# A change to a kernel

A Trainium2 kernel in raw Bass. Each change is traced through the code before it is run; then its result is given, and at the end why.

## The inputs

From the reference program:

~~~python
D_MODEL = 1024
BATCH = 1
SEQ = 2048
DEPTH = 1
DEC_BATCH = 1
DEC_SEQ = 32
PAST_LEN = 4096
CHUNK = 64
Q_BLOCK = 128
D_MIX = D_MODEL
RET_HEADS = 4
RET_DK = D_MIX // 2 // RET_HEADS
RET_DV = RET_DK
RET_WIDTH = RET_HEADS * RET_DV
DIFF_HEADS = 4
DIFF_DV = (D_MIX - RET_WIDTH) // DIFF_HEADS
DIFF_DK = DIFF_DV // 2
DIFF_WIDTH = DIFF_HEADS * DIFF_DV
IN_WIDTHS = (RET_HEADS * RET_DK, RET_HEADS * RET_DK, RET_WIDTH, RET_WIDTH,
             2 * DIFF_HEADS * DIFF_DK, 2 * DIFF_HEADS * DIFF_DK, DIFF_WIDTH)
D_IN = sum(IN_WIDTHS)
D_FF = 4 * D_MODEL
ROPE_THETA = 10000.0
NORM_EPS = 1e-6
SUBLN_EPS = 1e-5
NEG_INF = -1e30
kernel_name = 'hybrid_retention_diffattn_stream_step'
_drawn_inputs = setup_inputs
def setup_inputs(seed: int = 0) -> dict:
    key = jax.random.key(seed)
    ks = jax.random.split(key, 20)
    f32 = jnp.float32
    def gain(k, n):
        return 1.0 + 0.02 * jax.random.normal(k, (DEPTH, n), f32)
    return {
        'x_prompt': jax.random.normal(ks[0], (BATCH, SEQ, D_MODEL), f32),
        'x_sample': jax.random.normal(ks[1], (DEC_BATCH, DEC_SEQ, D_MODEL), f32),
        'cache_diff_k': jax.random.normal(ks[2], (DEPTH, DEC_BATCH, PAST_LEN, 2 * DIFF_HEADS, DIFF_DK), f32),
        'cache_diff_v': jax.random.normal(ks[3], (DEPTH, DEC_BATCH, PAST_LEN, DIFF_HEADS, DIFF_DV), f32),
        'state_ret': 0.5 * jax.random.normal(ks[4], (DEPTH, DEC_BATCH, RET_HEADS, RET_DK, RET_DV), f32),
        'norm_mix_pre': gain(ks[5], D_MODEL),
        'norm_mix_post': gain(ks[6], D_MODEL),
        'w_in': jax.random.normal(ks[7], (DEPTH, D_MODEL, D_IN), f32) * D_MODEL ** -0.5,
        'diff_subln': gain(ks[8], DIFF_DV),
        'lambda_q1': 0.1 * jax.random.normal(ks[9], (DEPTH, DIFF_DK), f32),
        'lambda_k1': 0.1 * jax.random.normal(ks[10], (DEPTH, DIFF_DK), f32),
        'lambda_q2': 0.1 * jax.random.normal(ks[11], (DEPTH, DIFF_DK), f32),
        'lambda_k2': 0.1 * jax.random.normal(ks[12], (DEPTH, DIFF_DK), f32),
        'w_out': jax.random.normal(ks[13], (DEPTH, D_MIX, D_MODEL), f32) * D_MIX ** -0.5,
        'norm_ffn_pre': gain(ks[14], D_MODEL),
        'norm_ffn_post': gain(ks[15], D_MODEL),
        'w_up': jax.random.normal(ks[16], (DEPTH, D_MODEL, D_FF), f32) * D_MODEL ** -0.5,
        'w_down': jax.random.normal(ks[17], (DEPTH, D_FF, D_MODEL), f32) * D_FF ** -0.5,
    }
def setup_inputs(seed=0):
    import zlib
    import numpy as np
    out = dict(_drawn_inputs(seed))
    spreads = {}
    factors = {'norm_mix_post': 3.687,
     'diff_subln': 4.524,
     'lambda_q1': 6.06,
     'lambda_k1': 8.0,
     'norm_ffn_pre': 13.34,
     'norm_ffn_post': 51.794,
     'lambda_q2': 8.0,
     'lambda_k2': 22.197}
    for name, (base, spread) in spreads.items():
        noise = np.random.default_rng([zlib.crc32(name.encode()), seed]).standard_normal(out[name].shape)
        drawn = base * np.exp(spread * noise) if base else spread * noise
        out[name] = __import__('jax').numpy.asarray(drawn.astype(out[name].dtype))
    for name, factor in factors.items():
        out[name] = (out[name] * factor).astype(out[name].dtype)
    return out
~~~

## The kernel

This version passes the check below. Parts that the changes do not touch are left out, as marked.

~~~python
import concourse.bass as bass
from concourse import mybir
from contextlib import ExitStack, contextmanager
import itertools
F32 = mybir.dt.float32
F32R = mybir.dt.float32r
BF16 = mybir.dt.bfloat16
ALU = mybir.AluOpType
ACT = mybir.ActivationFunctionType
AX = mybir.AxisListType
P = 128
CHUNK = 64
RET_HEADS = 4
DIFF_HEADS = 4
HD = 128
DK = 64
NORM_EPS = 1e-6
# ... lines 18 to 20 left out
N = 512
@contextmanager
def phase(nc, *more):
    before = nc.snapshot_sems()
# ... lines 25 to 30 left out
class Kept:
    def __init__(self, nc, tiles):
        self.ident = nc.alloc_sbuf_tensor("kept_ident", [P, P], F32)
        self.rstd_x = nc.alloc_sbuf_tensor("kept_rstd_x", [P, tiles + 1], F32)
        self.half = self.rstd_x[:, tiles:tiles + 1]
class Stage:
    pass
class Prep:
    def __init__(self, nc, ctx, tag, banks, d_model, rows, junk=None, in_place=False, depth=2):
        def sb(name, shape, dt=F32):
            return ctx.enter_context(nc.sbuf_tensor(f"{tag}_{name}", shape, dt))
        def sem(name):
            return nc.alloc_semaphore(f"{tag}_{name}")
        self.nc, self.d, self.kt = nc, d_model, d_model // P
        self.banks = banks
# ... lines 46 to 49 left out
        self.junk = sb("junk", [P, d_model], BF16) if junk is None else junk
# ... lines 51 to 53 left out
        self.half = sb("half", [P, 1])
        self.hi, self.lo = rows
        self.s_x = [sem(f"x_loaded{u}") for u in range(depth)]
        self.s_gain = sem("gain_loaded")
        self.s_ss = sem("sumsq")
        self.s_ms = sem("meansq")
        self.s_half = sem("half_set")
# ... lines 61 to 63 left out
        self.s_hi = sem("hT_hi")
        self.s_lo = sem("hT_lo")
    def load(self, sp, src, u, t1=None, rows=P):
        if t1 is not None:
            sp.wait_ge(self.s_xT, t1 - 2)
        sp.dma_start(self.x[u][0:rows, :], src).then_inc(self.s_x[u], 16)
    def act_meansq(self, act, u, n, t1):
        act.wait_ge(self.s_x[u], 16 * n)
        self.nc.scalar.activation(self.junk[:], self.x[u][:], ACT.Square,
                                  accum_out=self.ss[u][:]).then_inc(self.s_ss, 1)
        act.wait_ge(self.s_ss, t1)
        self.nc.scalar.activation(self.ms[u][:], self.ss[u][:], ACT.Copy, scale=1.0 / self.d,
                                  bias=NORM_EPS).then_inc(self.s_ms, 1)
# ... lines 77 to 79 left out
    def pool_rstd(self, pool, u, t1):
        pool.wait_ge(self.s_ms, t1)
        self.nc.gpsimd.tensor_tensor(out=self.rstd[u][:], in0=self.ms[u][:], in1=self.half[:],
                                     op=ALU.pow).then_inc(self.s_rstd, 1)
    def dve_xn(self, dve, u, t1):
        dve.wait_ge(self.s_rstd, t1)
        self.nc.vector.scalar_tensor_tensor(out=self.xn[u][:], in0=self.x[u][:], scalar=self.rstd[u][:],
                                            in1=self.gain[:], op0=ALU.mult,
                                            op1=ALU.mult).then_inc(self.s_xn, 1)
    def pe_transpose(self, pe, ident, t1, u=0, pair=0):
        pe.wait_ge(self.s_xn, t1)
        for k in range(self.kt):
            last = self.nc.tensor.transpose(self.banks[2 * pair + k // 4][:, (k % 4) * P:(k % 4 + 1) * P],
                                            self.xn[u][:, k * P:(k + 1) * P], ident)
        last.then_inc(self.s_xT, 1)
    def view(self, b, n):
        return self.banks[b][:, :].rearrange("p (k n) -> p k n", k=4)[:, :, 0:n]
    def act_hi(self, act, u, t1, n=P, pair=0):
        act.wait_ge(self.s_xT, t1)
        for b in range(2):
            self.nc.scalar.activation(self.hi[u][:, 4 * b:4 * b + 4, :], self.view(2 * pair + b, n),
                                      ACT.Copy).then_inc(self.s_hi, 1)
    def dve_lo(self, dve, u, t1, n=P, pair=0):
        for b in range(2):
            dve.wait_ge(self.s_hi, 2 * t1 - 1 + b)
            self.nc.vector.tensor_tensor(out=self.lo[u][:, 4 * b:4 * b + 4, :], in0=self.view(2 * pair + b, n),
                                         in1=self.hi[u][:, 4 * b:4 * b + 4, :].bitcast(F32),
                                         op=ALU.subtract).then_inc(self.s_lo, 1)
class Weights:
    def __init__(self, nc, ctx, tag, chunks, kt, staged=True, inner=None, like=None):
        def sb(name, shape, dt=F32, of=ctx):
            return of.enter_context(nc.sbuf_tensor(f"{tag}_{name}", shape, dt))
        def sem(name):
            return nc.alloc_semaphore(f"{tag}_{name}")
        self.nc, self.kt = nc, kt
# ... lines 115 to 126 left out
            both = [[sb(f"w{n}{c}", [P, kt, N], F32R, home[c]) for n in ("hi", "lo")] for c in range(chunks)]
            self.hi, self.lo = zip(*both)
        self.pieces = [(c, k) for c in range(chunks) for k in range(0, kt, self.deep)]
        self.s_raw = [sem(f"raw_loaded{i}") for i in range(len(self.stage))]
        self.s_hi = sem("w_hi")
        self.s_lo = sem("w_lo")
    def some(self, only):
        return list(enumerate(self.pieces))[only or slice(None)]
    def load(self, sp, w_kpn, col0, only=None):
        b = len(self.stage)
        for i, (c, k) in self.some(only):
            if i >= b:
                sp.wait_ge(self.s_lo, i - b + 1)
            sp.dma_start(self.stage[i % b], w_kpn[k:k + self.deep, :, col0 + c * N:col0 + (c + 1) * N]
                         .rearrange("k p n -> p k n")).then_inc(self.s_raw[i % b], 16)
    def act_hi(self, act, only=None):
        b = len(self.stage)
        for i, (c, k) in self.some(only):
            act.wait_ge(self.s_raw[i % b], 16 * (i // b + 1))
            self.nc.scalar.activation(self.hi[c][:, k:k + self.deep, :], self.stage[i % b],
                                      ACT.Copy).then_inc(self.s_hi, 1)
    def dve_lo(self, dve, only=None):
        b = len(self.stage)
        for i, (c, k) in self.some(only):
            dve.wait_ge(self.s_hi, i + 1)
# ... lines 152 to 162 stand in the diff
                last = self.nc.tensor.matmul(out, l[:, k, :], r[:, k, :], start=(k == 0 and q == 0),
                                             stop=(k == kt - 1 and q == 2))
        return last
def tiles(eng, pairs, body, first=0):
    with eng.Fori(first, pairs) as j:
        for u in range(2):
            body(2 * j + u, j + 1, u)
def following(t, n, u):
    return (t + 1, n, 1) if u == 0 else (t + 1, n + 1, 0)
def rope_views(z, heads, half):
    v = z.rearrange("p (h a d) -> p h a d", a=2, d=half)
    return v, v[:, :, ::-1, :]
def retention_stage(nc, hold, ctx, banks, keep, shared, seq, dec, x_p, x_s, gain, w_in, rope_tab, ret_tab, ident_d, state_in, turn_scratch,
                    ret_scratch, retT_scratch, rows_scratch, state_p, state_s):
    nt = seq // P
    ntile = nt + 1
    def sb(name, shape, dt=F32):
# ... lines 180 to 190 stand in the diff
    small = sb("small", [P, 12])
    qn, kn = sb("qn", [P, N]), sb("kn", [P, N])
    kg, vn = sb("kg", [P, N]), sb("vn", [P, N])
    gate, osc = sb("gate", [P, N]), sb("osc", [P, N])
    qkT = [sb("qT", [P, N]), sb("kT", [P, N])]
    (qT, kT), aT = qkT, sb("aT", [P, N])
    ro = [sb(f"ro{u}", [P, N]) for u in range(2)]
    state = [sb("state", [P, N]), sb("state_dec", [P, N])]
    ssr, msr, rsr = sb("ssr", [P, 4]), sb("msr", [P, 4]), sb("rsr", [P, 4])
    half4 = sb("half4", [P, 4])
    s_ident, s_small, s_decay, s_state = (sem("identity_loaded"), sem("factors_loaded"), sem("decay_loaded"),
                                          sem("state_loaded"))
    s_rope = [sem(f"rope_loaded{u}") for u in range(2)]
    s_z = sem("z_ready")
    s_ropeq = sem("rope_terms")
    s_qk = sem("qk_rotated")
    s_kg = sem("k_scaled")
    s_block = sem("qk_blocks_transposed")
    s_put = [[sem(f"{x}T_stored{u}") for u in range(2)] for x in "qk"]
    s_got = [[sem(f"{x}T_loaded{u}") for u in range(2)] for x in "qk"]
    s_v = sem("v_copied")
    s_g = sem("gate_ready")
    s_sc = sem("scores_ready")
    s_a = sem("scores_decayed")
    s_o = sem("o_ready")
    s_st = sem("state_terms")
    s_S = sem("state_ready")
    s_osc = sem("o_scaled")
    s_ssr = sem("o_sumsq")
    s_msr = sem("o_meansq")
    s_rsr = sem("o_rstd")
    s_ro, s_turn = sem("ret_out"), sem("ret_out_turned")
    s_out = [sem(f"ret_stored{u}") for u in range(2)]
    s_fin = sem("states_stored")
    s_rows = sem("split_rows_stored")
    xv = x_p[0].rearrange("(n p) d -> n p d", p=P)
    wv = w_in.rearrange("(k p) n -> k p n", p=P)
    rv = rope_tab.rearrange("(n p) c -> n p c", p=P)
    ov = ret_scratch.rearrange("(n p) c -> n p c", p=P)
    ovT = retT_scratch.rearrange("n (c j) (a i) -> n a j c i", j=32, i=32)
    put_v = turn_scratch.rearrange("u x (c j) (a i) -> u x a j c i", j=32, i=32)
    got_v = turn_scratch.rearrange("u x (h p) t -> u x p h t", p=P)
    log2 = [1.0 - 2.0 ** (-5.0 - h) for h in range(RET_HEADS)]
    def sync(sp):
        pre.load(sp, xv[0], 0)
# ... lines 236 to 262 stand in the diff
        def get(t, n, u, x, first=False):
            sp.wait_ge(s_put[x][u], 64 * n)
# ... lines 265 to 284 stand in the diff
        sp.wait_ge(s_ropeq, 2 * nt - 2)
        sp.dma_start(rope[0][:], rv[nt][:, 0:192]).then_inc(s_rope[0], 16)
        store_rows(nt - 2)
        yield "last rows asked for"
        store(nt - 1, 0, 0)
        turned(nt - 1, nt // 2, 1)
        store_rows(nt - 1)
        turned(nt, nt // 2 + 1, 0)
        store(nt, 0, 1)
        yield "last whole tile stored"
        sp.wait_ge(s_ro, nt + 1)
        sp.dma_start(ov[nt], ro[0][:]).then_inc(s_out[0], 16)
        sp.wait_ge(s_S, nt + 2)
        sp.dma_start(state_p.rearrange("h d v -> d h v"),
                     state[0][:].rearrange("d (h v) -> d h v", h=4)).then_inc(s_fin, 16)
        sp.dma_start(state_s.rearrange("h d v -> d h v"),
                     state[1][:].rearrange("d (h v) -> d h v", h=4)).then_inc(s_fin, 16)
        yield "everything stored"
        sp.wait_ge(s_fin, 32)
        sp.wait_ge(s_rows, 32 * nt)
        sp.wait_ge(s_out[0], 64 * (nt // 2 + 1) + 16)
        sp.wait_ge(s_out[1], 64 * (nt // 2 + 1))
    def gpsimd(pool):
        pre.pool_setup(pool)
        nc.gpsimd.memset(half4[:], -0.5).then_inc(pre.s_half, 1)
        pool.wait_ge(pre.s_half, 2)
# ... lines 311 to 351 stand in the diff
                next_weights[0](act)
            act.wait_ge(s_z, 4 * t + 4)
            nc.scalar.activation(gate[:], Z[1][:], ACT.Silu).then_inc(s_g, 1)
            if last:
                next_weights[1](act)
# ... lines 357 to 416 stand in the diff
                                    in0=O[:].rearrange("p (h d) -> p h d", h=4),
                                    in1=small[:, 0:4].unsqueeze(2).to_broadcast([P, 4, P]),
                                    op=ALU.mult).then_inc(s_osc, 1)
            dve.wait_ge(s_st, t + 1)
            for h in range(4):
                hs = slice(h * P, (h + 1) * P)
                last = nc.vector.scalar_tensor_tensor(out=S[:, hs], in0=S[:, hs],
                                                      scalar=float(log2[h] ** length), in1=QT[:, hs],
                                                      op0=ALU.mult, op1=ALU.add)
            last.then_inc(s_S, 1)
            dve.wait_ge(s_g, t + 1)
            dve.wait_ge(s_rsr, t + 1)
            for h in range(4):
                hs = slice(h * P, (h + 1) * P)
                last = nc.vector.scalar_tensor_tensor(out=ro[u][:, hs], in0=osc[:, hs],
                                                      scalar=rsr[:, h:h + 1], in1=gate[:, hs],
                                                      op0=ALU.mult, op1=ALU.mult)
            last.then_inc(s_ro, 1)
# ... lines 435 to 461 stand in the diff
                last = nc.tensor.matmul(SC[:, h * P:(h + 1) * P], kT[:, h * P:(h + 1) * P],
                                        qT[:, h * P:(h + 1) * P], start=True, stop=True)
            last.then_inc(s_sc, 1)
            pe.wait_ge(s_kg, t + 1)
            pe.wait_ge(s_v, t + 1)
            for h in range(4):
                hs = slice(h * P, (h + 1) * P)
                last = nc.tensor.matmul(QT[:, hs], kg[:, hs], vn[:, hs],
                                        start=True, stop=True)
            last.then_inc(s_st, 1)
            pe.wait_ge(s_a, t + 1)
            for h in range(4):
                hs = slice(h * P, (h + 1) * P)
                nc.tensor.matmul(O[:, hs], qT[:, hs], S[:, hs], start=True, stop=False)
# ... lines 476 to 483 stand in the diff
    me.sync, me.gpsimd, me.scalar, me.vector, me.tensor = sync, gpsimd, scalar, vector, tensor
    me.s_put, me.wt, me.s_z, me.s_xn, me.s_rows, me.s_v, me.s_g, me.s_osc = s_put, wt, s_z, pre.s_xn, s_rows, s_v, s_g, s_osc
    return me
def diff_projection_stage(nc, ctx, banks, keep, shared, before_it, seq, past, dec, rows_scratch, w_in, rope_tab, qT_scratch, kT_scratch,
                          k_p, v_p, k_s, v_s, cache_k, cache_v, subln, lambdas, mixd_scratch):
    nt = seq // P
# ... lines 490 to 495 left out
    def sb(name, shape, dt=F32):
        return ctx.enter_context(nc.sbuf_tensor(f"dp_{name}", shape, dt))
    def sem(name):
        return nc.alloc_semaphore(f"dp_{name}")
    me = Stage()
    Z, TD, SO, SQ = banks[0:3], banks[5:7], banks[7], (banks[7], banks[3])
    s_rows, s_half = [sem(f"split_rows_loaded{u}") for u in range(2)], sem("half_set")
    wt = Weights(nc, ctx, "dpw", 3, 8, like=before_it.wt)
    rope, rope_a, rope_b = shared.rope, shared.rope_a, shared.rope_b
# ... lines 505 to 512 stand in the diff
    turned = [sb(f"{n}_turned", [P, N]) for n in ("q", "k")]
    Sd = [Sall[:, g * keys:(g + 1) * keys] for g in range(2)]
    KTc, AT, vlate = wt.raw, wt.raw[0], wt.raw[1]
    vst = [vlate[:, i, :] for i in range(4)] + [k[:] for k in kst]
    junk, half = sb("junk", [P, HD], BF16), sb("half", [P, 1])
    qTd = sb("qTd", [P, 4, dec])
    lam = shared.lam[:].rearrange("p (a d) -> p a d", a=4)
# ... lines 520 to 523 left out
    osc, mixd = sb("osc", [P, HD]), sb("mixd", [P, HD])
    s_const = sem("constants_loaded")
    s_rope = [sem(f"rope_loaded{u}") for u in range(2)]
    s_z = sem("z_ready")
    s_ropeq = sem("rope_terms")
    s_qk = sem("qk_rotated")
    s_v = sem("v_copied")
# ... lines 531 to 543 left out
    wv = w_in.rearrange("(k p) n -> k p n", p=P)
    rv = rope_tab.rearrange("(n p) c -> n p c", p=P)
# ... lines 546 to 575 left out
    def sync(sp, earlier):
# ... lines 577 to 618 left out
        for j in jobs:
            u, n = ring(j)
            m = rows(j)
            for s in range(3):
# ... lines 623 to 636 left out
                if s == 1 and j == nt:
                    sp.wait_ge(s_turned[0], 64)
                    sp.wait_ge(s_turned[1], 64)
                    sp.wait_ge(s_qk, 2 * nt + 1)
                    sp.dma_start(keep.kn[:].rearrange("p (h t) -> p h t", h=4), first_v[1]).then_inc(keep.s_first, 16)
                if s == 1:
                    sp.wait_ge(s_qk, 2 * j + 2)
# ... lines 644 to 647 left out
                if s == 2:
                    sp.wait_ge(s_v, j + 1)
# ... lines 650 to 657 left out
    def gpsimd(pool):
        def load_rows(j):
            u = j % 2
            if j >= 2:
                pool.wait_ge(s_z, 3 * (j - 2) + 3)
            else:
                pool.wait_ge(before_it.s_z, 4 * nt + 4)
                pool.wait_ge(before_it.s_xn, nt + 1)
                pool.wait_ge(before_it.s_rows, 32 * nt)
            for i, part in enumerate((rows_h[u], rows_l[u])):
                nc.gpsimd.dma_start(part[:].rearrange("p k n -> p (k n)"),
                                    rows_scratch[i, j - 1]).then_inc(s_rows[u], 16)
        load_rows(1)
        nc.gpsimd.memset(half[:], -0.5).then_inc(s_half, 1)
        pool.wait_ge(s_half, 1)
        for j in jobs:
            u, n = ring(j)
            m = rows(j)
            if n >= 2:
                pool.wait_ge(s_out[u], 32 * (n - 1))
            if j == 2:
                pool.wait_ge(d_tr, 1)
            for i in range(2):
                if j >= 3:
                    pool.wait_ge(s_turn, 2 * (j - 3) + i + 1)
                pool.wait_ge(s_ropeq, 2 * j + 1 + i)
                nc.gpsimd.tensor_tensor(out=qk[u][i][0:m, :], in0=rope_a[i][0:m, :], in1=rope_b[i][0:m, :],
                                        op=ALU.add).then_inc(s_qk, 1)
            if j and slot_of(j, 0) <= A0 + nch - 3 < slot_of(j, 3):
                pool.wait_ge(d_av, nch - 4)
                nc.gpsimd.memset(AT[:, (nch - 1) % 4, 0:P], 0.0).then_inc(d_zero, 1)
            if j and slot_of(j, 0) <= A0 + nch + 1 < slot_of(j, 3):
                pool.wait_ge(d_mo, 1)
                nc.gpsimd.tensor_tensor(out=ro[:], in0=mo[:], in1=half[:], op=ALU.pow).then_inc(d_ro, 1)
            if j + 2 <= nt:
                load_rows(j + 2)
    def first_weights_hi(act):
        act.wait_ge(before_it.s_z, 4 * nt + 1)
        wt.act_hi(act, slice(0, 4))
    def second_weights_hi(act):
        act.wait_ge(before_it.s_z, 4 * nt + 2)
        wt.act_hi(act, slice(4, 8))
    def first_weights_lo(dve):
        wt.dve_lo(dve, slice(0, 4))
    def second_weights_lo(dve):
        wt.dve_lo(dve, slice(4, 8))
    def scalar(act):
        def decode(slot):
            if slot == 0:
                act.wait_ge(d_tr, 1)
                nc.scalar.activation(qTd[:], TD[0][:, :].rearrange("p (k n) -> p k n", k=4)[:, :, 0:dec],
                                     ACT.Copy, scale=float(DK) ** -0.5).then_inc(d_qT, 1)
            if slot == 3 * nch + 2:
                act.wait_ge(d_nm, 1)
                for g in range(2):
                    nc.scalar.activation(Sd[g], Sd[g], ACT.Exp, bias=nm[:, g:g + 1],
                                         accum_out=l[:, g:g + 1]).then_inc(d_e, 1)
            if A0 <= slot < A0 + nch:
# ... lines 716 to 724 left out
                else:
                    nc.scalar.activation(AT[:, g % 4, :], TD[g % 2][:], ACT.Copy).then_inc(d_at, 1)
            if slot == A0 + nch + 1:
                act.wait_ge(d_osc, 1)
                nc.scalar.activation(junk[:], osc[:], ACT.Square, accum_out=so[:]).then_inc(d_so, 1)
                act.wait_ge(d_so, 1)
                nc.scalar.activation(mo[:], so[:], ACT.Copy, scale=1.0 / HD, bias=SUBLN_EPS).then_inc(d_mo, 1)
# ... lines 732 to 757 left out
    def vector(dve):
# ... lines 759 to 771 left out
        def decode(slot):
            keys_turned(slot)
            e = score_in(slot)
            if e is not None:
# ... lines 776 to 778 left out
                nc.vector.tensor_scalar(Sd[g][:, c * N:c * N + w], SQ[g][:, 0:w], 1.0, None, ALU.mult, ALU.max,
                                        accum_out=mx[:, g, c:c + 1]).then_inc(d_sc, 1)
# ... lines 781 to 805 left out
        pair = lam.rearrange("p (a b) d -> p a b d", b=2)
# ... lines 807 to 819 left out
        for j in jobs:
# ... lines 821 to 825 left out
            for i in range(2):
# ... lines 827 to 831 left out
                z, zs = rope_views(Z[i][0:m, :], 8, 32)
                cos = rope[u][0:m, 0:32].unsqueeze(1).to_broadcast([m, 16, 32])
                sin = rope[u][0:m, 32:96].rearrange("p (a d) -> p a d", a=2).unsqueeze(1)\
# ... lines 835 to 847 left out
    def tensor(pe):
# ... lines 849 to 890 left out
        for j in jobs:
            u, m = j % 2, rows(j)
            if j:
                pe.wait_ge(s_rows[u], 32 * ((j + 1) // 2))
            else:
                pe.wait_ge(before_it.s_v, nt + 1)
            if j:
                pe.wait_ge(s_ropeq, 2 * j - 1)
            if j == 1:
                pe.wait_ge(before_it.s_osc, nt + 1)
            wt.project(pe, 0, rows_h[u], rows_l[u], Z[0][:], j == 0).then_inc(s_z, 1)
            if j:
                decode(slot_of(j, 0))
                pe.wait_ge(s_ropeq, 2 * j)
            if j == 0:
                pe.wait_ge(before_it.s_g, nt + 1)
            wt.project(pe, 1, rows_h[u], rows_l[u], Z[1][:], j == 0).then_inc(s_z, 1)
            if j:
                decode(slot_of(j, 1))
                pe.wait_ge(s_v, j)
            wt.project(pe, 2, rows_h[u], rows_l[u], Z[2][:], j == 0).then_inc(s_z, 1)
            if j:
                decode(slot_of(j, 2))
    me.sync, me.gpsimd, me.scalar, me.vector, me.tensor = sync, gpsimd, scalar, vector, tensor
    me.weights_hi, me.weights_lo = (first_weights_hi, second_weights_hi), (first_weights_lo, second_weights_lo)
    return me
def projection_phase(nc, banks, keep, dec, retention_args, diff_args):
    with phase(nc) as ctx:
# ... lines 919 to 925 stand in the diff
        shared.lam = sb("lam", [P, 4 * DK])
        with ExitStack() as first:
            ret = retention_stage(nc, ctx, first, banks, keep, shared, *retention_args)
        dif = diff_projection_stage(nc, ctx, banks, keep, shared, ret, *diff_args)
        with nc.Block() as block:
            @block.sync
            def _(sp):
                dif.sync(sp, ret.sync(sp))
            @block.gpsimd
# ... lines 935 to 937 left out
            @block.scalar
# ... lines 939 to 949 left out
def mix_stage(nc, ctx, banks, keep, seq, dec, x_p, x_s, qT_scratch, kT_scratch, ret_scratch, retT_scratch, mixd_scratch, v_p, w_out, gain,
              x1_scratch):
    nt = seq // P
# ... lines 953 to 955 left out
    ident, subw, nlam = keep.ident, keep.subw, keep.nlam
    me = Stage()
    def sb(name, shape, dt=F32):
        return ctx.enter_context(nc.sbuf_tensor(f"mix_{name}", shape, dt))
    def sem(name):
        return nc.alloc_semaphore(f"mix_{name}")
    SP_, T, O, Y = banks[0:4], banks[4:6], banks[6], banks[7]
    sb("apart", [P, N])
    KT = sb("KT", [P, 4, seq])
    V = sb("V", [P, nt, N])
    Sall = sb("S", [P, 4 * seq])
    S = [[Sall[:, (2 * b + m) * seq:(2 * b + m + 1) * seq] for m in range(2)] for b in range(2)]
    AT = sb("AT", [P, nt, P])
    kn = [keep.kn, keep.qn]
# ... lines 970 to 972 left out
    wt = Weights(nc, ctx, "mixw", 2, 8, staged=False)
    wt.stage = [V[:, nt - 8 + 2 * i:nt - 6 + 2 * i, :] for i in range(4)]
# ... lines 975 to 977 left out
    oscs, junk = [sb(f"osc{b}", [P, HD]) for b in range(2)], sb("junk", [P, 1024], BF16)
    half = keep.half
# ... lines 980 to 988 left out
    s_gain, s_dr = sem("gain_loaded"), sem("decode_rows_loaded")
# ... lines 990 to 996 left out
    s_qk = sem("pair_bank_filled")
# ... lines 998 to 1004 left out
    s_o = sem("o_psum")
    s_osc = sem("o_scaled")
    s_so, s_mo, s_ro = sem("o_sumsq"), sem("o_meansq"), sem("o_rstd")
# ... lines 1008 to 1012 left out
    wv = w_out.rearrange("(k p) n -> k p n", p=P)
    kTv, qTv = (x.rearrange("n (h p) t -> n p h t", p=P) for x in (kT_scratch, qT_scratch))
    vv = v_p.rearrange("(n p) h d -> n p (h d)", p=P)
    rv = ret_scratch.rearrange("(n p) c -> n p c", p=P)
    rTv = retT_scratch.rearrange("n (k p) t -> n p k t", p=P)
    xv = x_p[0].rearrange("(n p) d -> n p d", p=P)
# ... lines 1019 to 1506 left out
def ffn_stage(nc, ctx, banks, keep, before_it, seq, dec, x1_scratch, w_up, w_down, gain_pre, gain_post, y_p, y_s):
    nt = seq // P
# ... lines 1509 to 1511 left out
    G = F // GW
    blocks = [range(0, nt // 2), range(nt // 2, nt + 1)]
# ... lines 1514 to 1518 left out
    ident, rstd_x = keep.ident, keep.rstd_x
    me = Stage()
    def sb(name, shape, dt=F32):
        return ctx.enter_context(nc.sbuf_tensor(f"ffn_{name}", shape, dt))
    def sem(name):
        return nc.alloc_semaphore(f"ffn_{name}")
# ... lines 1525 to 1529 left out
    hTh, hTl = sb("hTh", [P, 8, wide], F32R), sb("hTl", [P, 8, wide], F32R)
# ... lines 1531 to 1537 left out
    junk = sb("junk", [P, 1024], BF16)
    half = keep.half
# ... lines 1540 to 1542 left out
    s_gain, s_gain_f = sem("gain_x_loaded"), sem("gain_f_loaded")
    s_x = [sem(f"x_loaded{u}") for u in range(4)]
    s_xn = sem("x_normed")
    s_xT, s_hi, s_lo = sem("xT_psum"), sem("hT_hi"), sem("hT_lo")
# ... lines 1547 to 1556 left out
    s_sf, s_mf, s_rf, s_fn, s_y, s_st = (sem("f_sumsq"), sem("f_meansq"), sem("f_rstd"), sem("f_normed"),
                                         sem("y_ready"), [[sem(f"y_stored{b}{u}") for u in range(2)] for b in range(2)])
# ... lines 1559 to 1624 left out
    def store(eng, queue, b, p):
        i, t, c = finished(b, p)
        if b:
            eng.wait_ge(s_yd, p + 1)
        else:
            eng.wait_ge(s_y, p + 1)
        if p >= 2:
            eng.wait_ge(s_st[b][p % 2], 16 * (p // 2))
        queue.dma_start(yv[t] if t < nt else y_s[0], facc[0:rows(t), i, :]).then_inc(s_st[b][p % 2], 16)
# ... lines 1634 to 1715 left out
        first, second = shapes
# ... lines 1717 to 1739 left out
        def down_hi(count, into=dnh):
# ... lines 1741 to 1870 left out
        def down_lo(piece, hi=dnh, lo=dnl):
# ... lines 1872 to 2092 left out
        def down(s, g, e, only=None):
# ... lines 2094 to 2216 left out
def mix_ffn_phase(nc, banks, keep, mix_args, ffn_args):
    with phase(nc, keep.s_last, keep.s_last_turned, keep.s_first) as ctx:
        keep.s_half = nc.alloc_semaphore("half_set")
# ... lines 2220 to 2250 left out
    rope = np.concatenate(cols, axis=1).astype(f)
# ... lines 2252 to 2254 left out
    scale = float(HD) ** -0.5
# ... lines 2256 to 2259 left out
    return rope, ret, np.eye(P, dtype=f)
def hybrid_stream_step(nc, ins, outs, seq, past, dec):
    y_p, y_s, k_p, v_p, state_p, k_s, v_s, state_s = outs
    banks = [nc.alloc_psum_tensor(f"bank{i}", [P, N], F32) for i in range(8)]
# ... lines 2264 to 2272 left out
    keep.kn, keep.qn = (nc.alloc_sbuf_tensor(f"kept_{n}", [P, N], F32) for n in ("kn", "qn"))
# ... lines 2274 to 2315 left out
~~~

## The check

Each version is built for the chip and then run in the instruction-level simulator with its race detector on. The run must end, and the outputs must be finite and agree with the reference within bounds. A version can fail by a data race, a semaphore race, a deadlock, NaN or inf, wrong values, a read of memory that it has not written, or a refusal by the build. The simulator fills memory that was never written with NaN and refuses most reads of bytes that still belong to an earlier tile. The race detector takes semaphore waits and drains, with what follows from them, as order. Queue order serves between TensorE's matmuls and transposes, except in the row-tile case below; on another engine it does not order a compute instruction's write after an earlier compute instruction's read, whatever the distance. It also counts as data races, when nothing orders them, two engines on one PSUM bank and 32-partition quadrant, reads included; two matmuls from different row tiles of one tiling mode into one bank and quadrant; and two Pool instructions in which different Q7 cores both read or both write the same 16 partitions, the cores being counted from each operand's start partition. A wait on an engine's compute instruction covers its earlier compute instructions. Most reads of SBUF or PSUM bytes last written under another tensor's name are refused, padding included.

## Change 1, to the kernel above

~~~diff
--- before.py
+++ after.py
@@ -152,11 +152,13 @@
             self.nc.vector.tensor_tensor(out=self.lo[c][:, k:k + self.deep, :], in0=self.stage[i % b],
                                          in1=self.hi[c][:, k:k + self.deep, :].bitcast(F32),
                                          op=ALU.subtract).then_inc(self.s_lo, 1)
-    def project(self, pe, c, hT_hi, hT_lo, out, by_piece=False):
+    def project(self, pe, c, hT_hi, hT_lo, out, by_piece=False, halfway=None):
         kt = self.kt
         if not by_piece:
             pe.wait_ge(self.s_lo, (c + 1) * kt // self.deep)
         for k in range(kt):
+            if halfway and k == kt // 2:
+                halfway()
             if by_piece and k % self.deep == 0:
                 pe.wait_ge(self.s_lo, (c * kt + k) // self.deep + 1)
             for q, (l, r) in enumerate(parts(hT_hi, hT_lo, self.hi[c], self.lo[c])):
@@ -180,11 +182,11 @@
         return ctx.enter_context(nc.sbuf_tensor(f"ret_{name}", shape, dt))
     def sem(name):
         return nc.alloc_semaphore(f"ret_{name}")
-    Z, T, QT, KT, SC, O = banks[0:2], banks[2:4], banks[4], banks[5], banks[6], banks[7]
+    Z, QT, SC, O = banks[0:2], banks[4], banks[6], banks[7]
     me = Stage()
     rope_a, rope_b = shared.rope_a, shared.rope_b
     wt = Weights(nc, hold, "retw", 4, 8, inner=ctx)
-    pre = Prep(nc, ctx, "retp", T, 1024, ([shared.rows_h], [shared.rows_l]), in_place=True)
+    pre = Prep(nc, ctx, "retp", banks[2:6], 1024, (shared.rows_h, shared.rows_l), in_place=True)
     rope = [sb(f"rope{u}", [P, 192]) for u in range(2)]
     ident = keep.ident
     decay = sb("decay", [P, 4 * P])
@@ -236,27 +238,22 @@
         sp.dma_start(ident[:], ident_d).then_inc(s_ident, 16)
         sp.dma_start(small[:], ret_tab[:, 4 * P:4 * P + 12]).then_inc(s_small, 16)
         sp.dma_start(pre.gain[:], gain.to_broadcast([P, 1024])).then_inc(pre.s_gain, 16)
-        wt.load(sp, wv, 0, slice(0, 4))
-        sp.dma_start(rope[0][:], rv[0][:, 0:192]).then_inc(s_rope[0], 16)
+        wt.load(sp, wv, 0, slice(0, 1))
         pre.load(sp, xv[1], 1)
-        wt.load(sp, wv, 0, slice(4, 8))
-        wt.load(sp, wv, 0, slice(8, 12))
-        sp.dma_start(decay[:], ret_tab[:, 0:4 * P]).then_inc(s_decay, 16)
-        wt.load(sp, wv, 0, slice(12, 16))
-        sp.dma_start(rope[1][:], rv[1][:, 0:192]).then_inc(s_rope[1], 16)
-        sp.dma_start(state[1][:].rearrange("d (h v) -> d h v", h=4),
-                     state_in.rearrange("h d v -> d h v")).then_inc(s_state, 16)
+        wt.load(sp, wv, 0, slice(1, 4))
+        for u in range(2):
+            sp.dma_start(rope[u][:], rv[u][:, 0:192]).then_inc(s_rope[u], 16)
         def store(t1, n, u):
             sp.wait_ge(s_turn, t1)
             for a in range(4):
                 sp.dma_start(ovT[t1 - 1][a], osc[a * 32:(a + 1) * 32, :].rearrange("p (c i) -> p c i", i=32))\
                     .then_inc(s_out[u], 16)
-        def store_rows(t):
+        def store_rows(t, r=0):
             sp.wait_ge(pre.s_lo, 2 * t + 2)
-            for i, part in enumerate((pre.hi[0], pre.lo[0])):
+            for i, part in enumerate((pre.hi[r], pre.lo[r])):
                 sp.dma_start(rows_scratch[i, t], part[:].rearrange("p k n -> p (k n)").bitcast(F32)).then_inc(s_rows, 16)
-        def put(t, u, x, pieces=range(4)):
-            sp.wait_ge(s_block, 2 * t + x + 1)
+        def put(t, u, x, pieces=range(4), block=None):
+            sp.wait_ge(s_block, block or 2 * t + x + 1)
             for a in pieces:
                 sp.dma_start(put_v[u, x, a], rope_b[x][a * 32:(a + 1) * 32, :].rearrange(
                     "p (c i) -> p c i", i=32)).then_inc(s_put[x][u], 16)
@@ -265,20 +262,40 @@
             if not first:
                 sp.wait_ge(s_o, t)
             sp.dma_start(qkT[x][:].rearrange("p (h t) -> p h t", h=4), got_v[u, x]).then_inc(s_got[x][u], 16)
-        def turned(t, n, u, first=False):
+        def turned(t, n, u):
             put(t, u, 0)
-            get(t, n, u, 0, first)
+            get(t, n, u, 0)
             put(t, u, 1, range(2))
-            get(t, n, u, 1, first)
-        def ahead(t, n, u, first=False):
+            get(t, n, u, 1)
+        def ahead(t, n, u):
             store_rows(t)
             pre.load(sp, xv[t + 2], u, t + 3)
-            turned(t, n, u, first)
+            turned(t, n, u)
             sp.wait_ge(s_ropeq, 2 * t + 2)
             sp.dma_start(rope[u][:], rv[t + 2][:, 0:192]).then_inc(s_rope[u], 16)
             store(t + 1, n, u)
-        ahead(0, 1, 0, True)
-        ahead(1, 1, 1)
+        wt.load(sp, wv, 0, slice(4, 8))
+        put(0, 0, 0, block=1)
+        wt.load(sp, wv, 0, slice(8, 12))
+        put(1, 1, 0, block=2)
+        wt.load(sp, wv, 0, slice(12, 16))
+        sp.dma_start(decay[:], ret_tab[:, 0:4 * P]).then_inc(s_decay, 16)
+        for t in range(2):
+            store_rows(t, t)
+            pre.load(sp, xv[t + 2], t, t + 3)
+        put(0, 0, 1, range(2), block=3)
+        get(0, 1, 0, 0, True)
+        get(0, 1, 0, 1, True)
+        put(1, 1, 1, range(2), block=4)
+        for t in range(2):
+            sp.wait_ge(s_ropeq, t + 3)
+            sp.dma_start(rope[t][:], rv[t + 2][:, 0:192]).then_inc(s_rope[t], 16)
+        sp.dma_start(state[1][:].rearrange("d (h v) -> d h v", h=4),
+                     state_in.rearrange("h d v -> d h v")).then_inc(s_state, 16)
+        get(1, 1, 1, 0)
+        get(1, 1, 1, 1)
+        store(1, 1, 0)
+        store(2, 1, 1)
         tiles(sp, nt // 2 - 1, ahead, 1)
         pre.load(sp, x_s[0], 0, nt + 1, dec)
         turned(nt - 2, nt // 2, 0)
@@ -311,41 +328,88 @@
         pool.sem_inc(s_out[0], 64)
         pool.sem_inc(s_out[1], 64)
         pre.pool_rstd(pool, 0, 1)
+        pre.pool_rstd(pool, 1, 2)
         pool.wait_ge(s_small, 16)
+        def rotate(count, i):
+            pool.wait_ge(s_ropeq, count)
+            nc.gpsimd.tensor_tensor(out=(qn, kn)[i][:], in0=rope_a[i][:], in1=rope_b[i][:],
+                                    op=ALU.add).then_inc(s_qk, 1)
+        def scale_k(c0=4):
+            nc.gpsimd.tensor_tensor(out=kg[:].rearrange("p (h d) -> p h d", h=4),
+                                    in0=kn[:].rearrange("p (h d) -> p h d", h=4),
+                                    in1=small[:, c0:c0 + 4].unsqueeze(2).to_broadcast([P, 4, P]),
+                                    op=ALU.mult).then_inc(s_kg, 1)
+        def o_rstd(t):
+            pool.wait_ge(s_msr, t + 1)
+            nc.gpsimd.tensor_tensor(out=rsr[:], in0=msr[:], in1=half4[:],
+                                    op=ALU.pow).then_inc(s_rsr, 1)
         def body(t, n, u, dec_tile=False):
             if not dec_tile:
                 t2, n2, u2 = following(t, n, u)
                 pre.pool_rstd(pool, u2, t2 + 1)
-            for i, dst in enumerate((qn, kn)):
-                pool.wait_ge(s_ropeq, 2 * t + 1 + i)
-                nc.gpsimd.tensor_tensor(out=dst[:], in0=rope_a[i][:], in1=rope_b[i][:],
-                                        op=ALU.add).then_inc(s_qk, 1)
+            rotate(2 * t + 1, 0)
+            rotate(2 * t + 2, 1)
             pool.wait_ge(s_qk, 2 * t + 2)
-            c0 = 8 if dec_tile else 4
-            nc.gpsimd.tensor_tensor(out=kg[:].rearrange("p (h d) -> p h d", h=4),
-                                    in0=kn[:].rearrange("p (h d) -> p h d", h=4),
-                                    in1=small[:, c0:c0 + 4].unsqueeze(2).to_broadcast([P, 4, P]),
-                                    op=ALU.mult).then_inc(s_kg, 1)
-            pool.wait_ge(s_msr, t + 1)
-            nc.gpsimd.tensor_tensor(out=rsr[:], in0=msr[:], in1=half4[:],
-                                    op=ALU.pow).then_inc(s_rsr, 1)
-        tiles(pool, nt // 2, body)
+            scale_k(8 if dec_tile else 4)
+            o_rstd(t)
+        rotate(1, 0)
+        rotate(2, 0)
+        rotate(3, 1)
+        pool.wait_ge(s_qk, 3)
+        scale_k()
+        pool.wait_ge(s_kg, 1)
+        rotate(4, 1)
+        pre.pool_rstd(pool, 0, 3)
+        o_rstd(0)
+        pool.wait_ge(s_qk, 4)
+        pool.wait_ge(s_st, 1)
+        scale_k()
+        o_rstd(1)
+        tiles(pool, nt // 2, body, 1)
         body(nt, nt // 2 + 1, 0, True)
     def scalar(act, next_weights):
-        pre.act_meansq(act, 0, 1, 1)
-        pre.act_hi(act, 0, 1)
-        wt.act_hi(act, slice(0, 8))
-        pre.act_meansq(act, 1, 1, 2)
-        wt.act_hi(act, slice(8, 16))
-        def body(t, n, u, last=False, first=False):
-            if not last:
-                t2, n2, u2 = following(t, n, u)
-                if not first:
-                    pre.act_meansq(act, u2, n2, t2 + 1)
-            act.wait_ge(s_block, 2 * t + 2)
+        def put_k(u, block):
+            act.wait_ge(s_block, block)
             for a in range(2, 4):
                 nc.scalar.dma_start(put_v[u, 1, a], rope_b[1][a * 32:(a + 1) * 32, :].rearrange(
                     "p (c i) -> p c i", i=32)).then_inc(s_put[1][u], 16)
+        def o_meansq(t):
+            act.wait_ge(s_osc, t + 1)
+            for h in range(4):
+                nc.scalar.activation(pre.junk[:, h * P:(h + 1) * P], osc[:, h * P:(h + 1) * P], ACT.Square,
+                                     accum_out=ssr[:, h:h + 1]).then_inc(s_ssr, 1)
+            act.wait_ge(s_ssr, 4 * t + 4)
+            nc.scalar.activation(msr[:], ssr[:], ACT.Copy, scale=1.0 / HD, bias=NORM_EPS).then_inc(s_msr, 1)
+        pre.act_meansq(act, 0, 1, 1)
+        pre.act_hi(act, 0, 1)
+        wt.act_hi(act, slice(0, 1))
+        pre.act_meansq(act, 1, 1, 2)
+        wt.act_hi(act, slice(1, 4))
+        pre.act_hi(act, 1, 2, pair=1)
+        wt.act_hi(act, slice(4, 14))
+        put_k(0, 3)
+        wt.act_hi(act, slice(14, 16))
+        put_k(1, 4)
+        act.wait_ge(s_z, 5)
+        nc.scalar.activation(vn[:], Z[0][:], ACT.Copy).then_inc(s_v, 1)
+        pre.act_meansq(act, 0, 2, 3)
+        act.wait_ge(s_z, 6)
+        nc.scalar.activation(gate[:], Z[1][:], ACT.Silu).then_inc(s_g, 1)
+        o_meansq(0)
+        act.wait_ge(s_z, 7)
+        act.wait_ge(s_o, 1)
+        nc.scalar.activation(vn[:], Z[0][:], ACT.Copy).then_inc(s_v, 1)
+        act.wait_ge(s_z, 8)
+        act.wait_ge(s_ro, 1)
+        nc.scalar.activation(gate[:], Z[1][:], ACT.Silu).then_inc(s_g, 1)
+        act.wait_ge(s_rows, 64)
+        pre.act_hi(act, 0, 3)
+        o_meansq(1)
+        def body(t, n, u, last=False):
+            if not last:
+                t2, n2, u2 = following(t, n, u)
+                pre.act_meansq(act, u2, n2, t2 + 1)
+            put_k(u, 2 * t + 2)
             act.wait_ge(s_z, 4 * t + 3)
             nc.scalar.activation(vn[:], Z[0][:], ACT.Copy).then_inc(s_v, 1)
             if last:
@@ -357,60 +421,45 @@
             if not last:
                 act.wait_ge(s_rows, 32 * t2)
                 pre.act_hi(act, 0, t2 + 1)
-            act.wait_ge(s_osc, t + 1)
-            for h in range(4):
-                nc.scalar.activation(pre.junk[:, h * P:(h + 1) * P], osc[:, h * P:(h + 1) * P], ACT.Square,
-                                     accum_out=ssr[:, h:h + 1]).then_inc(s_ssr, 1)
-            act.wait_ge(s_ssr, 4 * t + 4)
-            nc.scalar.activation(msr[:], ssr[:], ACT.Copy, scale=1.0 / HD, bias=NORM_EPS).then_inc(s_msr, 1)
-        body(0, 1, 0, first=True)
-        body(1, 1, 1)
+            o_meansq(t)
         tiles(act, nt // 2, body, 1)
         body(nt, nt // 2 + 1, 0, True)
     def vector(dve, next_weights):
-        nc.vector.memset(state[0][:], 0.0).then_inc(s_S, 1)
-        dve.wait_ge(pre.s_gain, 16)
-        pre.dve_xn(dve, 0, 1)
-        pre.dve_lo(dve, 0, 1)
-        wt.dve_lo(dve, slice(0, 8))
-        def body(t, n, u, dec_tile=False, first=False):
+        def terms(count, i, u):
+            dve.wait_ge(s_z, count)
+            z, zs = rope_views(Z[(count - 1) % 2 if count < 5 else i][:], 4, 64)
+            cos = rope[u][:, 0:64].unsqueeze(1).to_broadcast([P, 8, 64])
+            sin = rope[u][:, 64:192].rearrange("p (a d) -> p a d", a=2).unsqueeze(1)\
+                .to_broadcast([P, 4, 2, 64])
+            nc.vector.tensor_tensor(out=rope_a[i][:].rearrange("p (h d) -> p h d", d=64),
+                                    in0=z.rearrange("p h a d -> p (h a) d"), in1=cos,
+                                    op=ALU.mult)
+            nc.vector.tensor_tensor(out=rope_b[i][:].rearrange("p (h a d) -> p h a d", a=2, d=64),
+                                    in0=zs, in1=sin, op=ALU.mult).then_inc(s_ropeq, 1)
+        def blocks(count, i):
+            dve.wait_ge(s_qk, count)
+            nc.vector.transpose(out=rope_b[i][:], in_=(qn, kn)[i][:]).then_inc(s_block, 1)
+        def front(t, n, u, dec_tile=False):
+            if not dec_tile:
+                t2, n2, u2 = following(t, n, u)
+                pre.dve_xn(dve, u2, t2 + 1)
+            dve.wait_ge(s_rope[u], 16 * n)
+            for i in range(2):
+                dve.wait_ge(s_put[i][1 - u], 64 * n - 64 * (1 - u))
+                terms(4 * t + 1 + i, i, u)
+                blocks(2 * t + i + 1, i)
+            if dec_tile:
+                next_weights[0](dve)
+        def back(t, n, u, dec_tile=False):
             S = state[1 if dec_tile else 0]
             length = dec if dec_tile else P
-            if not dec_tile:
-                t2, n2, u2 = following(t, n, u)
-                if not first:
-                    pre.dve_xn(dve, u2, t2 + 1)
-            dve.wait_ge(s_rope[u], 16 * n)
-            for i in range(2):
-                dve.wait_ge(s_z, 4 * t + 1 + i)
-                if not first:
-                    dve.wait_ge(s_put[i][1 - u], 64 * n - 64 * (1 - u))
-                z, zs = rope_views(Z[i][:], 4, 64)
-                cos = rope[u][:, 0:64].unsqueeze(1).to_broadcast([P, 8, 64])
-                sin = rope[u][:, 64:192].rearrange("p (a d) -> p a d", a=2).unsqueeze(1)\
-                    .to_broadcast([P, 4, 2, 64])
-                nc.vector.tensor_tensor(out=rope_a[i][:].rearrange("p (h d) -> p h d", d=64),
-                                        in0=Z[i][:].rearrange("p (h d) -> p h d", d=64), in1=cos,
-                                        op=ALU.mult)
-                nc.vector.tensor_tensor(out=rope_b[i][:].rearrange("p (h a d) -> p h a d", a=2, d=64),
-                                        in0=zs, in1=sin, op=ALU.mult).then_inc(s_ropeq, 1)
-                if first:
-                    wt.dve_lo(dve, slice(8 + 4 * i, 12 + 4 * i))
-                dve.wait_ge(s_qk, 2 * t + i + 1)
-                nc.vector.transpose(out=rope_b[i][:], in_=(qn, kn)[i][:]).then_inc(s_block, 1)
-            if dec_tile:
-                next_weights[0](dve)
-            if first:
-                pre.dve_xn(dve, u2, t2 + 1)
-                dve.wait_ge(s_small, 16)
-                dve.wait_ge(s_decay, 16)
             dve.wait_ge(s_sc, t + 1)
             nc.vector.tensor_tensor(out=aT[:], in0=SC[:], in1=decay[:],
                                     op=ALU.mult).then_inc(s_a, 1)
-            if not dec_tile:
-                pre.dve_lo(dve, 0, t2 + 1)
-            else:
+            if dec_tile:
                 next_weights[1](dve)
+            elif n > 1 or u:
+                pre.dve_lo(dve, 0, t + 2)
             dve.wait_ge(s_o, t + 1)
             dve.wait_ge(s_out[1 - u], 64 * n + 64 * u)
             nc.vector.tensor_tensor(out=osc[:].rearrange("p (h d) -> p h d", h=4),
@@ -435,27 +484,62 @@
             if not dec_tile:
                 dve.wait_ge(s_ro, t + 1)
                 nc.vector.transpose(out=osc[:], in_=ro[u][:]).then_inc(s_turn, 1)
-        body(0, 1, 0, first=True)
-        body(1, 1, 1)
+        def body(t, n, u, dec_tile=False):
+            front(t, n, u, dec_tile)
+            back(t, n, u, dec_tile)
+        nc.vector.memset(state[0][:], 0.0).then_inc(s_S, 1)
+        dve.wait_ge(pre.s_gain, 16)
+        pre.dve_xn(dve, 0, 1)
+        pre.dve_lo(dve, 0, 1)
+        wt.dve_lo(dve, slice(0, 1))
+        pre.dve_xn(dve, 1, 2)
+        wt.dve_lo(dve, slice(1, 4))
+        pre.dve_lo(dve, 1, 2, pair=1)
+        wt.dve_lo(dve, slice(4, 6))
+        dve.wait_ge(s_rope[0], 16)
+        terms(1, 0, 0)
+        wt.dve_lo(dve, slice(6, 8))
+        blocks(1, 0)
+        wt.dve_lo(dve, slice(8, 9))
+        dve.wait_ge(s_rope[1], 16)
+        dve.wait_ge(s_put[0][0], 64)
+        terms(2, 0, 1)
+        wt.dve_lo(dve, slice(9, 10))
+        blocks(2, 0)
+        wt.dve_lo(dve, slice(10, 12))
+        terms(3, 1, 0)
+        wt.dve_lo(dve, slice(12, 13))
+        blocks(3, 1)
+        wt.dve_lo(dve, slice(13, 14))
+        dve.wait_ge(s_put[1][0], 64)
+        terms(4, 1, 1)
+        wt.dve_lo(dve, slice(14, 15))
+        blocks(4, 1)
+        wt.dve_lo(dve, slice(15, 16))
+        pre.dve_xn(dve, 0, 3)
+        dve.wait_ge(s_small, 16)
+        dve.wait_ge(s_decay, 16)
+        back(0, 1, 0)
+        back(1, 1, 1)
         tiles(dve, nt // 2, body, 1)
         dve.wait_ge(s_state, 16)
         body(nt, nt // 2 + 1, 0, True)
     def tensor(pe):
-        pe.wait_ge(s_ident, 16)
-        pre.pe_transpose(pe, ident[:], 1)
-        def body(t, n, u, dec_tile=False, first=False):
+        def body(t, n, u, dec_tile=False):
             S = state[1 if dec_tile else 0]
             pe.wait_ge(pre.s_lo, 2 * t + 2)
-            wt.project(pe, 0, pre.hi[0], pre.lo[0], Z[0][:], first).then_inc(s_z, 1)
-            wt.project(pe, 1, pre.hi[0], pre.lo[0], Z[1][:], first).then_inc(s_z, 1)
+            wt.project(pe, 0, pre.hi[0], pre.lo[0], Z[0][:]).then_inc(s_z, 1)
+            wt.project(pe, 1, pre.hi[0], pre.lo[0], Z[1][:]).then_inc(s_z, 1)
             pe.wait_ge(s_ropeq, 2 * t + 1)
-            wt.project(pe, 2, pre.hi[0], pre.lo[0], Z[0][:], first).then_inc(s_z, 1)
+            wt.project(pe, 2, pre.hi[0], pre.lo[0], Z[0][:]).then_inc(s_z, 1)
             pe.wait_ge(s_S, t + 1)
             pe.wait_ge(s_ropeq, 2 * t + 2)
-            wt.project(pe, 3, pre.hi[0], pre.lo[0], Z[1][:], first).then_inc(s_z, 1)
+            wt.project(pe, 3, pre.hi[0], pre.lo[0], Z[1][:]).then_inc(s_z, 1)
             if not dec_tile:
                 t2, n2, u2 = following(t, n, u)
                 pre.pe_transpose(pe, ident[:], t2 + 1, u2)
+            attend(t, n, u, S)
+        def attend(t, n, u, S):
             pe.wait_ge(s_got[0][u], 16 * n)
             pe.wait_ge(s_got[1][u], 16 * n)
             for h in range(4):
@@ -476,8 +560,30 @@
                 last = nc.tensor.matmul(O[:, hs], aT[:, hs], vn[:, hs],
                                         start=False, stop=True)
             last.then_inc(s_o, 1)
-        body(0, 1, 0, first=True)
-        body(1, 1, 1)
+        def project(c, t, bank, **how):
+            wt.project(pe, c, pre.hi[t], pre.lo[t], Z[bank][:], **how).then_inc(s_z, 1)
+        pe.wait_ge(s_ident, 16)
+        pre.pe_transpose(pe, ident[:], 1)
+        pe.wait_ge(pre.s_lo, 2)
+        project(0, 0, 0, by_piece=True, halfway=lambda: pre.pe_transpose(pe, ident[:], 2, 1, 1))
+        pe.wait_ge(pre.s_lo, 4)
+        project(0, 1, 1)
+        pe.wait_ge(s_ropeq, 1)
+        project(1, 0, 0, by_piece=True)
+        pe.wait_ge(s_ropeq, 2)
+        project(1, 1, 1)
+        pe.wait_ge(s_ropeq, 3)
+        project(2, 0, 0, by_piece=True)
+        pe.wait_ge(s_S, 1)
+        pe.wait_ge(s_ropeq, 4)
+        project(3, 0, 1, by_piece=True)
+        attend(0, 1, 0, state[0])
+        project(2, 1, 0)
+        pe.wait_ge(s_S, 2)
+        pe.wait_ge(s_g, 1)
+        project(3, 1, 1)
+        pre.pe_transpose(pe, ident[:], 3, 0)
+        attend(1, 1, 1, state[0])
         tiles(pe, nt // 2, body, 1)
         pe.wait_ge(s_state, 16)
         body(nt, nt // 2 + 1, 0, True)
@@ -505,8 +611,7 @@
     ident, subw, nlam = keep.ident, keep.subw, keep.nlam
     kst = [sb(f"kst{i}", [P, N]) for i in range(4)]
     Sall = sb("S", [P, 2 * keys])
-    rows_h = [shared.rows_h, sb("hTh1", [P, 8, P], F32R)]
-    rows_l = [shared.rows_l, sb("hTl1", [P, 8, P], F32R)]
+    rows_h, rows_l = shared.rows_h, shared.rows_l
     qk = [[sb(f"{n}{u}", [P, N]) for n in ("q", "k")] for u in range(2)]
     vn = [sb(f"v{u}", [P, N]) for u in range(2)]
     sb("apart", [P, N])
@@ -919,7 +1024,8 @@
         def sb(name, shape, dt=F32):
             return ctx.enter_context(nc.sbuf_tensor(f"proj_{name}", shape, dt))
         shared = Stage()
-        shared.rows_h, shared.rows_l = sb("hTh0", [P, 8, P], F32R), sb("hTl0", [P, 8, P], F32R)
+        shared.rows_h = [sb(f"hTh{u}", [P, 8, P], F32R) for u in range(2)]
+        shared.rows_l = [sb(f"hTl{u}", [P, 8, P], F32R) for u in range(2)]
         shared.rope = [sb(f"rope{u}", [P, 96]) for u in range(2)]
         shared.rope_a = [keep.kn, keep.qn]
         shared.rope_b = [sb(f"rope_b{i}", [P, N]) for i in range(2)]
~~~

### Trace

1. The diff, in order.
- `project`: gains `halfway`, called at k = 4.
- Retention banks: `Prep` gets banks 2 to 5 and `(shared.rows_h, shared.rows_l)` as lists. Pair 1 is banks 4 and 5, and bank 4 is also `QT`.
- `sync`: tiles 0 and 1 become an explicit interleaved prologue; it touches s_put, s_got, s_rope, s_rows, s_out and `block=`.
- `gpsimd`: `rotate`, `scale_k`, `o_rstd`, and a two-tile prologue.
- `scalar`: `put_k`, `o_meansq`, a prologue.
- `vector`: `terms`, `blocks`, `front`, `back`, a prologue.
- `tensor`: `attend`, and a prologue projecting both tiles chunk by chunk.
- `diff_projection_stage`: the `dp_hTh1` and `dp_hTl1` tensors go, replaced by the shared pair.
- `projection_phase`: shared rows become two of each, [P,8,P] F32R.

2. Startup order. Four chunks give sixteen weight pieces over kt = 8, so `deep` is 2. SP loads pieces 0 to 3, then 4 to 7, then `put(0,0,0,block=1)`. Could the block wait starve the weights? DVE reaches `blocks(1, 0)` after `wt.dve_lo(slice(6, 8))`, whose pieces SP loads before that put. `terms(1,0,0)` needs z = 1, for which PE needs w_lo 1 to 4 and x_normed 2. `pre.dve_xn(dve, 1, 2)` follows piece 0 on DVE, and ACT forms mean square 2 after piece 0. ACT's `pre.act_hi(act, 1, 2, pair=1)` needs xT 2, given at k = 4 after pieces 0 and 1; DVE splits 1 to 3 without that ACT step. No cycle.

3. Second stretch. SP loads 8 to 11, waits s_block 2, and loads 12 to 15. DVE splits 8 before `terms(2)`, 9 before `blocks(2)`, and 10 and 11 afterwards. Piece 12 comes after SP passes block 2. `dve.wait_ge(s_put[1][0], 64)` needs two SP puts and two from ACT's `put_k(0, 3)`, which follows ACT piece 13. SP gets there by s_lo 12, xT 2 and block 3, all available. This closes.

4. Banks Z. The z order is 1:Z0, 2:Z1, 3:Z0, 4:Z1, 5:Z0, 6:Z1, 7:Z0, 8:Z1. Overwrites 3, 4, 5 and 6 wait s_ropeq 1, 2, 3 and 4. Overwrite 7 follows `pe.wait_ge(s_v, t + 1)` in attend(0), and 8 follows s_g 1. In tile 2, s_v 2 was waited in attend(1); pre.s_lo 6 follows ACT's `act_hi(0, 3)`, which follows gate 2. All reads precede their overwrites.

5. Bank 4. Does the QT matmul meet a reader of the second transpose? ACT and DVE read pair 1 before pre.s_lo 4, which PE waits before z = 2. `halfway` starts its own groups in banks 4 and 5, so the bank 0 group keeps its written-bits, which the Trainium skill's PSUM page ties to bank and quadrant.

6. Shared temporaries. `terms(2)` rewrites rope_a[0] after `blocks(1)` waited s_qk 1, and rope_b[0] after s_put[0][0] 64. `terms(4)` has qk 3 and s_put[1][0] 64. `rotate(2,0)` overwrites qn after s_ropeq 2, behind DVE's transpose. `rotate(4,1)` overwrites kn after `pool.wait_ge(s_kg, 1)` and ropeq 4. The second kg write waits s_st 1. For vn and gate, s_o 1 and s_ro 1 guard tile 1.

7. Turned operands and output. `get(1,1,1,0)` waits s_o 1 before qT is replaced. osc of tile 1 waits s_out[0] 128: 64 from Pool plus 64 from `store(1,1,0)`, which needs only s_turn 1 from `back(0)`. ssr reuse follows s_osc 2, which DVE gives after s_rsr 1. No deadlock.

8. Loop handover at t = 2. z is 8, pre.s_lo 6, s_xT 3, s_S 3, s_block 4. `front` waits s_rope[0] 32 (two loads) and s_put[i][1] 64. x[1] needs 32, from xv[1] and xv[3]. A middle trip, t = 3, n = 2, u = 1, waits s_put[i][0] 128, matching two tiles of 64. The last tile, nt = 16, n = 9, u = 0, waits s_put[i][1] 512, from eight odd tiles. Counts agree.

9. Python tests on counters. `if count < 5` and `elif n > 1 or u` see plain integers in the prologue, but in `tiles` they see expressions of the loop register from `eng.Fori`. Either the comparison is refused, or a true result would index `Z` by an expression; if false, `i` is used. What these expressions answer is not printed, so this is a risk without a verdict of its own.

10. Row buffers in the diff stage. `load_rows(1)` rewrites rows_h[1] after before_it.s_rows 32·nt and s_z 4·nt + 4. Tile 1's stores and matmuls are over. The name stays the same, so that hand-over closes.

11. Space. In the diff stage, two 4096-byte tensors leave and two arrive. In the retention stage nothing leaves, so its peak grows by 8192 bytes. Bytes per partition before the change:
- Weights: 4 chunks × 2 × 16384 = 131072. The stages are `wt.raw`, later used as four [P,N] slices each for `AT` and `vlate`: 16384. Sum 147456.
- Prep in place: x 8192, gain 4096, junk 2048, small ones about 28. Sum 161820.
- rope 1536, decay 2048, small 48: 165452.
- Nine [P,N] tensors (qn, kn, kg, vn, gate, osc, qT, kT, aT) 18432, ro 4096, state 4096, four [P,4] tensors 64: 192140.
- Shared: rows 8192, rope 768, rope_b 4096, lam 1024: 206220.
- Kept: ident 512, rstd_x 72, kn and qn 4096, subw and nlam about 516: 211416.

12. The Trainium skill's SBUF page gives 224 KiB active less 16 KiB of DMA-descriptor scratch, about 208 KiB = 212992 bytes. The passing version is about 1.5 KiB below that. After the change it is 211416 + 8192 = 219608 bytes, about 6.5 KiB above.

13. Could a printed line give that back? `KT` was a PSUM bank, and removing it frees no SBUF. `T` likewise. `in_place=True` stood already. `with ExitStack() as first` frees retention tensors only after `retention_stage` has returned, and `shared` is allocated before it. All four chunks are made in one list for c in range(chunks), so the inner home does not reduce this peak. The raw and Prep allocations are in lines left out; their sizes come from use. Nothing printed returns 8 KiB.

14. Weighing. Order, banks and counts hold throughout, including the riskiest new access, the transpose into banks 4 and 5, closed by pre.s_lo 4. The retention stage, however, needs about 219.6 kB where about 213 kB is usable. Allocation happens while building, before any instruction runs, so a refusal for space is met first. The loop-register comparisons, if they fail, also stop the build. The remaining doubt is the unprinted allocation lines and the builder's exact limit. The forecast is a refusal by the build.

Verdict before the run: the build refuses it (chance of passing: 30 in 100).

### Result

The version failed with a data race.

~~~text
RaceCondition: Single-core race (core 0)
READ(ret_gate) without proper synchronization with prior op WRITE(dp_half) which is Pool instruction #95, but this READ is only synchronized with Pool instructions through #92.
Prior Instruction I-796 :  PL Memset out=[dt.float32@dp_half_set:[[1, 128], [1, 1]]] mode=Const constant=3204448256  update:S[dp_half_set]++1
Current Instruction I-1711 : DVE TensorScalarPtr out=[dt.float32@ret_ro0_set+128:[[512, 128], [1, 128]]] in=[dt.float32@ret_osc_set+128:[[512, 128], [1, 128]], dt.float32@ret_rsr_set+1:[[4, 128], [1, 1]], dt.float32@ret_gate_set+128:[[512, 128], [1, 128]]] op0=AluOpType.mult reverse0=False op1=AluOpType.mult reverse1=False apply_transpose=False is_tensor_scalar_addr=False is_scalar_tensor_tensor=True is_tensor_tensor_scan=False negate_second_output=False 
~~~

## Trying a fix

DVE reads ret_gate in the final product into ret_ro0, while Pool's memset of dp_half (#95) uses the same bytes; that read is ordered only with Pool through #92. With `first` closed, the diff tensors reuse its space. Removing dp_hTh1 and dp_hTl1 lowers the later ones by 8192 bytes. Likely, counted from the inner weights, dp_half moves from 68096, in ret_aT, to 59904, in ret_gate. `load_rows(1)` waits s_z, s_xn and s_rows, none of which covers the last product. Pool needs s_ro at nt + 1; keeping the rows shared preserves the change. The small tensors behind it likely land on gate and osc too, where DVE's queue does not order a write after its own read, so the lambda code gets the same wait.

~~~diff
--- before.py
+++ after.py
@@ -590,4 +590,5 @@
     me.sync, me.gpsimd, me.scalar, me.vector, me.tensor = sync, gpsimd, scalar, vector, tensor
     me.s_put, me.wt, me.s_z, me.s_xn, me.s_rows, me.s_v, me.s_g, me.s_osc = s_put, wt, s_z, pre.s_xn, s_rows, s_v, s_g, s_osc
+    me.s_ro = s_ro
     return me
 def diff_projection_stage(nc, ctx, banks, keep, shared, before_it, seq, past, dec, rows_scratch, w_in, rope_tab, qT_scratch, kT_scratch,
@@ -774,4 +775,5 @@
                                     rows_scratch[i, j - 1]).then_inc(s_rows[u], 16)
         load_rows(1)
+        pool.wait_ge(before_it.s_ro, nt + 1)
         nc.gpsimd.memset(half[:], -0.5).then_inc(s_half, 1)
         pool.wait_ge(s_half, 1)
@@ -909,4 +911,5 @@
                                                op0=ALU.mult, op1=ALU.mult).then_inc(d_mix, 1)
         dve.wait_ge(s_const, 16 * 5)
+        dve.wait_ge(before_it.s_ro, nt + 1)
         pair = lam.rearrange("p (a b) d -> p a b d", b=2)
         nc.vector.tensor_tensor(out=pair[:, :, 0, :], in0=pair[:, :, 0, :], in1=pair[:, :, 1, :],
~~~

Each of the nt + 1 tiles adds one to s_ro after its last gate read, so the memset follows every such read. Pool has already issued the last `o_rstd`, which that product needs, so no cycle shows in printed lines; DVE's wait is on its own earlier work. No bytes are added. The main risk is another shifted tensor whose first write stands in a left-out line and lacks an order, or a dependence hidden in the left-out sync code. A pass is more likely than not. Chance of passing: 72 in 100.

The patched version passed the check.

The pass confirms that the Pool wait cures the fault; it was not run on a chip. It gives up the overlap of the memset with DVE's last product; the second wait holds the lambda code until that product has finished. The DVE wait, placed by a guess at left-out lines, was not tested alone. The addresses rest on such lines too. "lowers the later ones by 8192 bytes" holds only as counted from the inner weights: the shared rows grow by 8192, so `dp_half` likely keeps its address and `ret_gate` moves up.

## Why change 1 failed

The deciding rule is the check's: semaphore waits and drains, with what follows from them, are order between two engines. Before the change, likely placement alone kept Pool's early memset off the gate. A chip could be harmed: the Trainium skill's architecture page calls unsynchronised access to the same memory a real hazard, and -0.5 could replace one gate value per partition.

The trace in hindsight. Step 10 is right about the row buffers, but its scope was too narrow. It closed the removal of `dp_hTh1` and `dp_hTl1` with "The name stays the same", and asked only about the row buffers. It left unasked which retention tensors the other `dp_` tensors now lie on. `with ExitStack() as first`, the two 4096-byte tensors added to `shared`, and the memset right after `load_rows(1)` showed where to look: retention memory shifts against the later `dp_` tensors, and the memset waits for nothing that DVE does last.

The forecast that steps 11 to 14 lead to, a refusal for space, is refuted: the kernel built and ran. The growth by 8192 bytes in step 11 is true, and so is step 13's finding that no printed line gives it back. The additions to 219608 are right, but the tensor sizes were partly inferred. Either that total or the 212992-byte limit does not describe this build, and a sum resting on inference was allowed to decide. Step 9's comparisons did not stop the build either. Step 14's "Order, banks and counts hold throughout" was too wide, since first writes of the second stage were not matched with late reads of the first.

To carry over. When a change moves or resizes tensors around a freed region that a later stage reuses, take each first write of that stage and find the wait or drain that puts it after the last reads and writes of those bytes by the earlier stage on every other engine, and on its own engine too where queue order does not serve; placement that happened to keep them apart is no order.
